# A change to a kernel

A Trainium2 kernel in Tile. Each change is traced through the code before it is run; then its result is given, and at the end why.

## The inputs

From the reference program:

~~~python
D_MODEL = 2048
BATCH = 1
SEQ = 512
DEPTH = 1
N_META = 16
CHUNK = 128
PAD = CHUNK - N_META
A_HEADS = 8
A_DK = 64
A_DV = 2 * A_DK
Q_W = A_HEADS * 2 * A_DK
V_W = A_HEADS * A_DV
D_SSM = D_MODEL
S_HEADDIM = 64
S_HEADS = D_SSM // S_HEADDIM
S_GROUPS = 4
S_HPG = S_HEADS // S_GROUPS
S_STATE = 128
S_CONV = 4
CONV_DIM = D_SSM + 2 * S_GROUPS * S_STATE
SPLIT_SIZES = [Q_W, Q_W, V_W, V_W, D_SSM, CONV_DIM, S_HEADS, D_MODEL, D_MODEL]
P_IN = sum(SPLIT_SIZES)
SPLIT_IDX = [int(v) for v in np.cumsum(SPLIT_SIZES)[:-1]]
EPS = 1e-6
NEG = -1e30
kernel_name = 'hybrid_diffattn_ssd_gated_merge'
_first_inputs = setup_inputs
_narrow_inputs = setup_inputs
~~~

The reference program's inputs, by name, type and shape:

~~~text
x: float32 [1, 512, 2048]
meta: float32 [16, 2048]
norm_g: float32 [1, 2048]
w_in: float32 [1, 2048, 13344]
conv_w: float32 [1, 4, 3072]
conv_b: float32 [1, 3072]
dt_bias: float32 [1, 32]
a_log: float32 [1, 32]
d_skip: float32 [1, 32]
ssm_norm_g: float32 [1, 2048]
lam_q1: float32 [1, 64]
lam_k1: float32 [1, 64]
lam_q2: float32 [1, 64]
lam_k2: float32 [1, 64]
subln_g: float32 [1, 128]
w_br_attn: float32 [1, 1024, 2048]
w_br_ssm: float32 [1, 2048, 2048]
w_out: float32 [1, 2048, 2048]
final_g: float32 [2048]
~~~

## The kernel

This version passes the check below. Parts that the changes do not touch are left out, as marked.

~~~python
from contextlib import ExitStack
import numpy as np
import concourse.bass as bass
import concourse.tile as tile
from concourse import mybir
from concourse._compat import with_exitstack
from concourse.masks import make_identity
F32 = mybir.dt.float32
F32R = mybir.dt.float32r
AF = mybir.ActivationFunctionType
ALU = mybir.AluOpType
PSUM = bass.MemoryType.PSUM
DRAM = bass.MemoryType.DRAM
P = 128
D = 2048
S = 512
M = 16
L = S + M
HL = L // 2
KT = D // P
NT = S // P
EPS = 1e-6
NH = 8
NG = 4
HPG = 8
LAM_INIT = 0.2
FAR = 1e33
MA_FIRST = 4
C_Q, C_K, C_V, C_G, C_Z, C_X = 0, 1024, 2048, 3072, 4096, 6144
C_B, C_C, C_DT, C_MA, C_MS = 8192, 8704, 9216, 9248, 11296
ORDER = ("P1", "P5", "P6", "P7", "P4", "P2", "P3")
K_IN = (list(range(8)), list(range(8, 16)))
K_ATT = ([0, 2, 4, 6], [1, 3, 5, 7])
K_SSM = ([4 * g + j for g in range(NG) for j in range(2)], [4 * g + 2 + j for g in range(NG) for j in range(2)])
def plan():
    def gate(name, i):
        return (name, i, "S", "in", [({"ma": C_MA, "ms": C_MS, "z": C_Z}[name] + 256 * i, 256)])
    jobs = [("ma", 0, "F", "in", [(C_MA, 256)]), ("dt", 0, "F", "dt", [(0, P)])]
    for h in range(NH):
        jobs.append(("qk", h, "S", "in", [(C_Q + P * h, P), (C_K + P * h, P)]))
        jobs.append(("vg", h, "S", "in", [(C_V + P * h, P), (C_G + P * h, P)]))
    jobs += [gate("ma", i) for i in range(1, MA_FIRST)]
    for g in range(NG):
        jobs.append(("bc", g, "S", "in", [(C_B + P * g, P), (C_C + P * g, P)]))
    for j in range(8):
        jobs.append(("xs", j, "S", "in", [(C_X + 256 * j, 256)]))
    rest = [("ma", i) for i in range(MA_FIRST, 8)] + [("ms", i) for i in range(8)]
    for g in range(NG):
        jobs += [gate("z", 2 * g), gate("z", 2 * g + 1)]
        for _ in range((2, 2, 2, 6)[g]):
            jobs.append(gate(*rest.pop(0)))
    for i in range(8):
        jobs.append(("ya", i, "F", "att", [(256 * i, 256)]))
    for i in range(8):
        jobs.append(("ys", i, "S", "ssm", [(256 * i, 256)]))
    for i in range(4):
        jobs.append(("out", i, "T", "out", [(512 * i, 512)]))
    return jobs
def halves(mat):
    return {"in": K_IN, "att": K_ATT, "ssm": K_SSM}[mat]
def pack_weights(mats):
    out = []
    for _, _, form, mat, cols in plan():
        w = mats[mat]
        w = np.concatenate([w[:, c:c + n] for c, n in cols], axis=1)
        w = w.reshape(-1, P, w.shape[1])
        if form == "S":
            k0, k1 = halves(mat)
            blocks = [w[k0, :, :P], w[k0, :, P:], w[k1, :, P:], w[k1, :, :P]]
            w = np.concatenate([b.transpose(1, 0, 2).reshape(P, -1) for b in blocks], axis=1)
            out.append(w.reshape(P, -1, 1024).transpose(1, 0, 2))
        else:
            kt = 1024 // w.shape[2]
            out.append(w.reshape(-1, kt, P, w.shape[2]).transpose(0, 2, 1, 3).reshape(-1, P, 1024))
    return np.ascontiguousarray(np.concatenate(out, axis=0))
@with_exitstack
def block_kernel(ctx, tc, t_in, out):
    nc = tc.nc
    act, dve, pool, pe, sp = nc.scalar, nc.vector, nc.gpsimd, nc.tensor, nc.sync
    wd = t_in["w_all"]
    jobs = plan()
    const = ctx.enter_context(tc.tile_pool(name="const", bufs=1))
    wp = ctx.enter_context(tc.tile_pool(name="wp", bufs=1))
    xb = ctx.enter_context(tc.tile_pool(name="xb", bufs=1))
    dram = ctx.enter_context(tc.tile_pool(name="dram", bufs=1, space=DRAM))
    pss = ctx.enter_context(tc.tile_pool(name="pss", bufs=1, space=PSUM))
    def side_ps():
        return pss.tile([P, 512], F32, tag="s", bufs=4, name="s_ps")
    def dense_ps():
        return psd.tile([P, 512], F32, tag="d", bufs=ps_bufs, name="d_ps")
    d_ths = dram.tile([KT, P, S], F32, name="d_ths")
    d_tha = dram.tile([KT, P, S], F32, name="d_tha")
    d_t1 = dram.tile([KT, P, S], F32, name="d_t1")
    d_yg = dram.tile([2, 2, P, 8, 256], F32, name="d_yg")
    d_oa = dram.tile([2, 2, P, 4, 256], F32, name="d_oa")
    d_acs = dram.tile([32, S], F32, name="d_acs")
    d_dt = dram.tile([32, L], F32, name="d_dt")
    d_x = dram.tile([24, P, L], F32, name="d_x")
    d_sz = dram.tile([KT, P, S], F32, name="d_sz")
    tiles_of = []
    n_tiles = 0
    for _, _, form, mat, _ in jobs:
        n = 2 if mat in ("att", "dt") else 8 if form == "T" else 4
        tiles_of.append(list(range(n_tiles, n_tiles + n)))
        n_tiles += n
    WB = 5
    wt = {}
    wstate = {"next": 0, "done": 0}
    def pump(most=1 << 30):
        while wstate["next"] < min(wstate["done"] + WB, n_tiles, most):
            i = wstate["next"]
            w = wp.tile([P, 1024], F32, tag="w", bufs=WB, name="w")
            sp.dma_start(w, wd[i])
            wt[i] = w
            wstate["next"] += 1
    def release(n=1):
        wstate["done"] += n
        pump()
    def split(src, n=512):
        h = wp.tile([P, 512], F32R, tag="wh", bufs=5, name="wh")
        l = wp.tile([P, 512], F32R, tag="wl", bufs=5, name="wl")
        act.activation(h[:, :n], src, AF.Copy)
        dve.tensor_tensor(l[:, :n], src, h[:, :n].bitcast(F32), ALU.subtract)
        return h, l
    def padd(dst, a, b):
        pool.tensor_tensor(dst, a, b, ALU.add)
    def psub(dst, a, b):
        pool.tensor_tensor(dst, a, b, ALU.subtract)
    def vsub(dst, a, b):
        dve.tensor_tensor(dst, a, b, ALU.subtract)
    def vadd(dst, a, b):
        dve.tensor_tensor(dst, a, b, ALU.add)
    def pmul(dst, a, b):
        pool.tensor_tensor(dst, a, b, ALU.mult)
    tasks, active = [], []
    pace = {"space": 4, "since": 1 << 30, "max": 3, "steps": 1}
    def run_side():
        pace["since"] += 1
        if tasks and len(active) < pace["max"] and pace["since"] >= pace["space"]:
            active.append(tasks.pop(0))
            pace["since"] = 0
        for g in list(active):
            if next(g, 0) is not None:
                active.remove(g)
    def drain():
        while tasks or active:
            run_side()
    xv = {}
    TOK = {"P1": "B11", "P5": "T1", "P6": "T2", "P7": "T3", "P4": "T4", "P2": "B21", "P3": "B22"}
    def strassen(ji, width, lo, dst, fin, add=None):
        mat = jobs[ji][3]
        kp = 4 if mat == "att" else 8
        nu = kp // 4
        st = {}
        add = add or padd
        def block(b, u):
            at = {"A11": 0, "A21": 1, "A22": 2, "A12": 3}[b] * nu + u
            return wt[tiles_of[ji][at // 2]][:, (at % 2) * 512:(at % 2 + 1) * 512]
        def sums(p, u):
            us = slice(u * 512, (u + 1) * 512)
            pump()
            if p == "P5":
                if u == 0:
                    st["S"] = wp.tile([P, 1024], F32, tag="S", bufs=1, name="S")
                padd(st["S"][:, us], block("A21", u), block("A22", u))
            elif p == "P6":
                psub(st["S"][:, us], st["S"][:, us], block("A11", u))
            elif p == "P7":
                psub(block("A21", u), block("A11", u), block("A21", u))
            elif p == "P3":
                psub(block("A12", u), block("A12", u), st["S"][:, us])
        def prep(p, u):
            pump()
            if p in ("P5", "P6"):
                return split(st["S"][:, u * 512:(u + 1) * 512])
            r = split(block({"P1": "A11", "P7": "A21", "P4": "A22", "P2": "A12", "P3": "A12"}[p], u))
            if u == nu - 1:
                release({"P7": 2, "P4": 1, "P3": 1}.get(p, 0))
            return r
        def ctile(tag):
            st[tag] = wp.tile([P, HL], F32, tag=tag, bufs=1, name=tag)
            return st[tag][:, :width]
        def quadrant(f, n, eng, a, b):
            d = dst(f, n)
            skip = width - d.shape[-1]
            eng(d, a[:, skip:width], b[:, skip:width])
            later(lambda: fin(f, n, d))
        def post(p, ps):
# ... lines 189 to 196 left out
            elif p == "P7":
                vadd(ctile("u3"), a, st["u2"][:, :width])
                quadrant(1, 1, add, st["u3"], st["c5"])
            elif p == "P4":
                quadrant(1, 0, vadd, a, st["u3"])
            elif p == "P2":
                quadrant(0, 0, vadd, a, st["c1"])
            else:
                quadrant(0, 1, vadd, a, st["u4"])
        def mm(p, u, h, l):
            if u == 0:
                st["ps"] = dense_ps()
            ps = st["ps"]
            xh, xl = xv[TOK[p]]
            for k in range(4):
                kk = 4 * u + k
                ks = slice(k * P, (k + 1) * P)
                for i, (a, x) in enumerate(((h, xh), (h, xl), (l, xh))):
                    pe.matmul(ps[:, :width], lhsT=a[:, ks], rhs=x[:, kk, lo:lo + width],
                              start=(kk == 0 and i == 0), stop=(kk == kp - 1 and i == 2))
            if u == nu - 1:
                later(lambda: post(p, ps))
        for p in ORDER:
            for u in range(nu):
                yield (lambda p=p, u=u: sums(p, u)), (lambda p=p, u=u: prep(p, u)), (lambda hl, p=p, u=u: mm(p, u, *hl))
    def plain(ji, evac, lo=0, width=256, banks=None):
        form, mat = jobs[ji][2], jobs[ji][3]
        nc_ = len(tiles_of[ji])
        st = {}
        def prep(c, u):
            pump()
            r = split(wt[tiles_of[ji][c]][:, u * 512:(u + 1) * 512])
            if u == 1:
                release(1)
            return r
        def tok(kk):
            if mat in ("att", "out"):
                return ("B11", "B12") if kk % 2 == 0 else ("B21", "B22"), kk // 2
            return ("B11", "B12") if kk < 8 else ("B21", "B22"), kk % 8
        def mm(c, u, h, l):
            first, last = c == 0 and u == 0, c == nc_ - 1 and u == 1
            if form == "T":
                if first:
                    st["b"] = [dense_ps() for _ in range(NT)]
                q, ki = tok(2 * c + u)
                for t in range(NT):
                    xh, xl = xv[q[t // 2]]
                    ts = slice(lo + (t % 2) * P, lo + (t % 2 + 1) * P)
                    for i, (a, b) in enumerate(((xh, h), (xl, h), (xh, l))):
                        pe.matmul(st["b"][t], lhsT=a[:, ki, ts], rhs=b,
                                  start=(first and i == 0), stop=(last and i == 2))
                    if last:
                        evac(t, st["b"][t])
                return
            nf = 1 if mat == "dt" else 2
            kt = 4 // nf
            if first:
                st["b"] = banks() if banks else [dense_ps() for _ in range(2 * nf)]
            for f in range(nf):
                for n in range(2):
                    b = st["b"][2 * f + n]
                    for k in range(kt):
                        q, ki = tok(2 * kt * c + kt * u + k)
                        xh, xl = xv[q[n]]
                        cs = slice(k * nf * P + f * P, k * nf * P + (f + 1) * P)
                        for i, (a, x) in enumerate(((h, xh), (h, xl), (l, xh))):
                            pe.matmul(b[:, :width], lhsT=a[:, cs], rhs=x[:, ki, lo:lo + width],
                                      start=(first and k == 0 and i == 0), stop=(last and k == kt - 1 and i == 2))
                    if last:
                        evac(f, n, b[:, :width])
        for c in range(nc_):
            for u in range(2):
                yield None, (lambda c=c, u=u: prep(c, u)), (lambda hl, c=c, u=u: mm(c, u, *hl))
    SUMS, LOOK = 2, 3
    summed, waiting, posts = [], [], []
    def later(fn, units=1):
        posts.append([units, fn])
    def run_posts():
        due, rest = [], []
        for e in posts:
            e[0] -= 1
            (rest if e[0] >= 0 else due).append(e)
        posts[:] = rest
        for _, fn in due:
            fn()
    def run_unit():
        hl, mm, beside, after = waiting.pop(0)
        mm(hl)
        run_posts()
        if after is not None:
            later(after, 6)
        if beside:
            for _ in range(pace["steps"]):
                run_side()
    def prepare():
        prep, *rest = summed.pop(0)
        waiting.append((prep(), *rest))
        if len(waiting) > LOOK:
            run_unit()
    def dense(units, beside=True, after=None, before=None):
        units = list(units)
        for i, (sums, prep, mm) in enumerate(units):
            if len(summed) >= SUMS:
                prepare()
            if before and i in before:
                before[i]()
            if sums:
                sums()
            summed.append((prep, mm, beside, after if i == len(units) - 1 else None))
    def flush_units():
        while summed:
            prepare()
        while waiting:
            run_unit()
    def flush():
        flush_units()
        while posts:
            run_posts()
    job_at = {(j[0], j[1]): ji for ji, j in enumerate(jobs)}
    def cload(name, shape, pl=None):
        t = (pl or const).tile(shape, F32, name=f"c_{name}")
        sp.dma_start(t, t_in[name])
        return t
    def xslot(pl, tag, shape):
        n = shape[0] * shape[1]
        t = pl.tile([P, 8 * (256 if pl is yp else HL)], F32R, tag=tag, bufs={"x": 8, "y": 6}[tag], name=tag)
        return t[:, :n].rearrange("p (k n) -> p k n", k=shape[0])
    def xsplit(dst, src, ks):
        h, l = dst
        act.activation(h[:, ks], src, AF.Copy)
        dve.tensor_tensor(l[:, ks], src, h[:, ks].bitcast(F32), ALU.subtract)
    gn = cload("norm_g", [P, KT])
    actx = ExitStack()
    yp = None
    ps_bufs = 3
    psd = actx.enter_context(tc.tile_pool(name="psd", bufs=1, space=PSUM))
    pso = actx.enter_context(tc.tile_pool(name="pso", bufs=1, space=PSUM))
    xt = actx.enter_context(tc.tile_pool(name="xt", bufs=1))
    gq = actx.enter_context(tc.tile_pool(name="gq", bufs=2))
    stx = ExitStack()
    st0 = stx.enter_context(tc.tile_pool(name="st0", bufs=1))
    for v in ("B11", "T1", "B22", "B21"):
        xv[v] = tuple(xslot(xb, "x", (8, HL)) for _ in range(2))
    for v in ("B12",):
        xv[v] = tuple(xslot(xt, "y", (8, HL)) for _ in range(2))
    quad = {}
    HK = (slice(0, 4), slice(4, 8))
    G = lambda v: gn[:, 0:8] if v[1] == "1" else gn[:, 8:16]
    def quad_load(pl, v, i, tag):
        q = pl.tile([P, 8, HL], F32, tag=tag, name=f"q_{v}")
        for ks in HK:
            sp.dma_start(q[:, ks], t_in["xT"][i, :, ks])
        return q
    for i, v in enumerate(("B11", "B12", "B22", "B21")):
        quad[v] = quad_load(st0, v, i, "q" + v)
        pump(i + 1)
    def gmul(eng, v, ks):
        q = quad[v][:, ks]
        g4 = G(v)[:, ks].unsqueeze(2).to_broadcast([P, 4, HL])
        if eng is act:
            for k in range(ks.start, ks.stop):
                act.activation(quad[v][:, k], quad[v][:, k], AF.Copy, scale=G(v)[:, k:k + 1])
        elif eng is pool:
            pmul(q, q, g4)
        else:
            dve.tensor_tensor(q, q, g4, ALU.mult)
    q11, q12, q22, q21 = (quad[v] for v in ("B11", "B12", "B22", "B21"))
    def raw(v, ks, eng):
        gmul(eng, v, ks)
        xsplit(xv[v], quad[v][:, ks], ks)
    def x_pair(va, vb, ks, ea, eb):
        raw(va, ks, ea)
        raw(vb, ks, eb)
    def x_t(v, d, p, m, eng):
        for ks in HK:
            eng.tensor_tensor(d[:, ks], p[:, ks], m[:, ks], ALU.subtract)
            xsplit(xv[v], d[:, ks], ks)
    ident = const.tile([P, P], F32, name="ident")
    make_identity(nc, ident)
    mhalf = const.tile([P, 8], F32, name="mhalf")
    pool.memset(mhalf, -0.5)
    rb = const.tile([P, 2, HL], F32, name="rb")
    r5 = const.tile([P, NT + 1], F32, name="r5")
    rh5 = const.tile([P, NT + 1], F32, name="rh5")
    ss = const.tile([P, NT + 1, 2], F32, name="ss")
    s5 = const.tile([P, NT + 1], F32, name="s5")
    nlam = const.tile([P, 1], F32, name="nlam")
    ls = const.tile([P, 2], F32, name="ls")
    gat = cload("subln_g", [P, 1])
    def token_scale():
        dve.memset(ss, 0.0)
        for t in range(NT):
            xw = xslot(xt, "y", (1, D))[:, 0].bitcast(F32)
            sp.dma_start(xw, t_in["x"][t * P:(t + 1) * P])
            for i in range(2):
                act.activation(xw[:, 1024 * i:1024 * (i + 1)], xw[:, 1024 * i:1024 * (i + 1)], AF.Square,
                               accum_out=ss[:, t, i:i + 1])
        for i in range(2):
            xw = wp.tile([P, 1024], F32, tag="S", bufs=1, name="S")[:M]
            sp.dma_start(xw, t_in["meta"][:, 1024 * i:1024 * (i + 1)])
            act.activation(xw, xw, AF.Square, accum_out=ss[:M, NT, i:i + 1])
        dve.tensor_reduce(s5, ss, mybir.AxisListType.X, ALU.add)
        dve.tensor_scalar(s5, s5, 1.0 / D, EPS, ALU.mult, ALU.add)
        pool.tensor_tensor(r5, s5, mhalf[:, :NT + 1], ALU.pow)
        dve.tensor_scalar(rh5, r5, 0.5, None, ALU.mult)
        ps = side_ps()
        for t in range(NT):
# ... lines 404 to 406 left out
        ps = side_ps()
        pe.matmul(ps[:, :M], lhsT=r5[:M, NT:NT + 1].to_broadcast([M, P]), rhs=ident[:M, :M],
                  start=True, stop=True)
        act.activation(rb[:, :, :8], ps[:, :M].rearrange("p (n t) -> p n t", n=2), AF.Copy)
        lv = st0.tile([P, 4, 64], F32, name="lv")
        sp.dma_start(lv, t_in["lam"])
        for i in range(2):
            dve.tensor_tensor(lv[:, i, :], lv[:, 2 * i, :], lv[:, 2 * i + 1, :], ALU.mult)
        dve.tensor_reduce(ls, lv[:, 0:2, :], mybir.AxisListType.X, ALU.add)
        act.activation(ls, ls, AF.Exp)
        dve.scalar_tensor_tensor(nlam, ls[:, 1:2], -LAM_INIT, ls[:, 0:1], ALU.add, ALU.subtract)
        dve.tensor_scalar(gat, gat, 0.5 * (1.0 - LAM_INIT), None, ALU.mult)
    def rbr(n):
        return rb[:, n, 8:]
    def to_natural(dst, d, n):
        pmul(dst[:, 8 * n:8 * n + 8], d[:, :8], rb[:, n, :8])
        pmul(dst[:, M + 256 * n:M + 256 * (n + 1)], d[:, 8:], rb[:, n, 8:])
    def gate_job(name, idx, spill):
        th = {}
        def dst(f, n):
            if f not in th:
                th[f] = gq.tile([P, S], F32, tag="gth", bufs=2, name="gth")
            return th[f][:, 256 * n:256 * (n + 1)]
        def fin(f, n, d):
            def squash():
                act.activation(d, d, AF.Tanh, scale=0.5)
                act.activation(d, d, AF.Copy, bias=1.0)
                if (f, n) in ((1, 0), (0, 1)):
                    sp.dma_start(spill[2 * idx + f], th[f])
            pmul(d, d, rbr(n))
            later(squash, 3)
        return strassen(job_at[name, idx], 256, 8, dst, fin, vadd)
    def copy_out(f, n, b):
        if n == 0:
            gath[f] = gq.tile([P, S], F32, tag="gth", bufs=2, name="gth")
        d = gath[f][:, 256 * n:256 * (n + 1)]
        if f == 0:
            act.activation(d, b, AF.Copy)
        else:
            dve.tensor_copy(d, b)
        def squash():
            act.activation(d, d, AF.Tanh, scale=0.5)
            act.activation(d, d, AF.Copy, bias=1.0)
            if n == 1:
                sp.dma_start(d_tha[f], gath[f])
        later(lambda: pmul(d, d, rbr(n)), 12)
        later(squash, 15)
    gath = {}
    dense(plain(job_at["ma", 0], copy_out, 8, 256, lambda: [dense_ps() for _ in range(3)] + [side_ps()]), before={
        0: lambda: x_pair("B11", "B12", HK[0], dve, act), 1: lambda: x_pair("B11", "B12", HK[1], dve, act),
        2: lambda: x_pair("B21", "B22", HK[0], dve, act), 3: lambda: x_pair("B21", "B22", HK[1], dve, act),
        4: lambda: x_t("T1", q11, q12, q11, dve),
        5: token_scale})
    dtc = st0.tile([P, L], F32, tag="xh", name="xh")[:32]
    def dt_out(f, n, b):
        act.activation(dtc[:, HL * n:HL * (n + 1)], b[:32], AF.Copy)
        def scaled():
            d = dtc[:, HL * n:HL * (n + 1)]
            dve.tensor_tensor(d, d, rb[:32, n], ALU.mult)
            sp.dma_start(d_dt[:, 8 * n:8 * n + 8], d[:, :8])
            sp.dma_start(d_dt[:, M + 256 * n:M + 256 * (n + 1)], d[:, 8:])
        later(scaled, 14)
    def late(v, d, p, m, eng):
        xv[v] = tuple(xslot(xt, "y", (8, HL)) for _ in range(2))
        x_t(v, d, p, m, eng)
    dense(plain(job_at["dt", 0], dt_out, 0, HL), before={
        0: lambda: late("T2", q11, q22, q11, dve), 1: lambda: late("T3", q12, q22, q12, pool)})
    flush_units()
    late("T4", q11, q21, q11, dve)
# ... lines 476 to 478 left out
    ab = atx.enter_context(tc.tile_pool(name="att", bufs=2))
    tb = ab.tile([P, 912], F32, tag="tb", bufs=1, name="tb")
# ... lines 481 to 484 left out
    def qk_job(hd, qT, kT):
        scale = -0.125 * 2.0 ** (hd + 1)
        def dst(f, n):
            if f == 0:
                return qT[:, 256 * n:256 * (n + 1)]
            return ab.tile([P, HL], F32, tag="ct", bufs=2, name="ct")
        def fin(f, n, d):
            if f == 0:
                dve.scalar_tensor_tensor(d, d, scale, rbr(n), ALU.mult, ALU.mult)
            else:
                to_natural(kT, d, n)
        return strassen(job_at["qk", hd], HL, 0, dst, fin)
    def vg_job(hd, vT, sg):
        def dst(f, n):
            if f == 1:
                return sg[:, 256 * n:256 * (n + 1)]
            return ab.tile([P, HL], F32, tag="ct", bufs=2, name="ct")
        def fin(f, n, d):
            if f == 1:
                th = ab.tile([P, 256], F32, tag="gt", bufs=2, name="gt")
                pmul(d, d, rbr(n))
                later(lambda: act.activation(th, d, AF.Tanh, scale=0.5), 3)
                later(lambda: dve.scalar_tensor_tensor(d, th, 1.0, d, ALU.add, ALU.mult), 4)
                return
            to_natural(vT, d, n)
        return strassen(job_at["vg", hd], HL, 0, dst, fin)
    def attn_rows(hd, i, qT, kT, vt, hs):
# ... lines 512 to 514 left out
        to = P * (3 - i)
        if i == 0:
            hs["sm"] = ab.tile([P, 2, NT], F32, tag="sm", bufs=2, name="sm")
            hs["o"] = pso.tile([P, NT, P], F32, tag="o", bufs=1, name="o_ps")
        sm, o_ps = hs["sm"], hs["o"]
        mn = ab.tile([P, 4], F32, tag="mn", bufs=3, name="mn")
        pr, pq = [], {}
        def scores(m):
            ms = slice(64 * m, 64 * m + 64)
            pq[m] = [side_ps()[:, :n0], side_ps()[:, :n - n0] if n > n0 else None]
            pe.matmul(pq[m][0], lhsT=qT[ms, i * P:(i + 1) * P], rhs=kT[ms, :n0], start=True, stop=True)
            if n > n0:
                pe.matmul(pq[m][1], lhsT=qT[ms, i * P:(i + 1) * P], rhs=kT[ms, n0:n], start=True, stop=True)
        def biased(m):
            s_ = ab.tile([P, L], F32, tag="sc", bufs=SC, name="sc")
            dve.tensor_tensor_reduce(out=s_[:, :n0], in0=pq[m][0], in1=tb[:, to:to + n0], scale=1.0,
                                     scalar=FAR, op0=ALU.add, op1=ALU.min, accum_out=mn[:, m:m + 1])
            if n > n0:
                dve.tensor_tensor_reduce(out=s_[:, n0:n], in0=pq[m][1], in1=tb[:, to + n0:to + n], scale=1.0,
                                         scalar=FAR, op0=ALU.add, op1=ALU.min, accum_out=mn[:, 2 + m:3 + m])
            pr.append(s_)
# ... lines 536 to 554 left out
        cc = ab.tile([P, 1], F32, tag="cc", bufs=2, name="cc")
# ... lines 556 to 560 left out
        at = ab.tile([P, 4, P], F32, tag="at", bufs=1, name="at")
        ax = ab.tile([M, P], F32, tag="ax", bufs=1, name="ax")
        ps = side_ps()
# ... lines 564 to 575 left out
    def attn_out(hd, sg, hs):
        for _ in range(4):
            yield
        sm, o_ps = hs["sm"], hs["o"]
        ssq = ab.tile([P, NT], F32, tag="ssq", bufs=2, name="ssq")
        r0 = ab.tile([P, NT], F32, tag="r0", bufs=2, name="r0")
        og = ab.tile([P, NT, P], F32, tag="og", bufs=1, name="og")
# ... lines 583 to 594 left out
        ps = side_ps()
# ... lines 596 to 601 left out
    def v_tokens(vT, vt):
        ps = side_ps()
        for j in range(4):
            pe.transpose(ps[:, j * P:(j + 1) * P], vT[:, j * P:(j + 1) * P], ident)
        px = side_ps()
        pe.transpose(px[:M, :P], vT[:, 4 * P:], ident)
        yield
        act.activation(vt[:, 0:4, :], ps, AF.Copy)
        act.activation(vt[:M, 4, :], px[:M, :P], AF.Copy)
        yield
    SC = 2
    def head_tasks(hd, qT, kT, vT, vt, sg):
        hs = {}
        tasks.append(v_tokens(vT, vt))
        for i in range(NT):
            tasks.append(attn_rows(hd, i, qT, kT, vt, hs))
        tasks.append(attn_out(hd, sg, hs))
    for hd in range(NH):
        qT = ab.tile([P, S], F32, tag="qT", bufs=2, name="qT")
        kT = ab.tile([P, L], F32, tag="kT", bufs=2, name="kT")
        vT = ab.tile([P, L], F32, tag="vT", bufs=1, name="vT")
        vt = ab.tile([P, 5, P], F32, tag="vt", bufs=2, name="vt")
        sg = ab.tile([P, S], F32, tag="sg", bufs=2, name="sg")
        dense(qk_job(hd, qT, kT))
        dense(vg_job(hd, vT, sg), after=lambda a=(hd, qT, kT, vT, vt, sg): head_tasks(*a))
# ... lines 627 to 631 left out
    with tc.tile_pool(name="conv", bufs=2) as sb:
# ... lines 633 to 636 left out
        def conv(raw, ft):
            v = sb.tile([P, L], F32, tag="cv", bufs=3, name="cv")
            th = sb.tile([P, L], F32, tag="cth", bufs=2, name="cth")
            def taps():
                for j in (2, 1, 0):
                    dve.scalar_tensor_tensor(v, raw[:, j:j + L], cw[:, ft, j:j + 1], v, ALU.mult, ALU.add)
            def gated():
                dve.scalar_tensor_tensor(v, th, 1.0, v, ALU.add, ALU.mult)
                sp.dma_start(d_x[ft], v)
            act.activation(v, raw[:, 3:3 + L], AF.Identity, scale=cw[:, ft, 3:4], bias=cb[:, ft:ft + 1])
            later(taps)
            later(lambda: act.activation(th, v, AF.Tanh), 2)
            later(gated, 3)
        def conv_job(ji, fts):
            raws = {}
            def dst(f, n):
                return sb.tile([P, HL], F32, tag="ct", bufs=3, name="ct")
            def fin(f, n, d):
                if f not in raws:
                    raws[f] = sb.tile([P, L + 3], F32, tag="raw", bufs=3, name="raw")
                    pool.memset(raws[f][:, 0:3], 0.0)
                to_natural(raws[f][:, 3:], d, n)
                if (f, n) in ((1, 0), (0, 1)):
                    later(lambda: conv(raws[f], fts[f]), 2)
            return strassen(ji, HL, 0, dst, fin)
        for g in range(NG):
            dense(conv_job(job_at["bc", g], [16 + g, 20 + g]))
        for j in range(8):
            dense(conv_job(job_at["xs", j], [2 * j, 2 * j + 1]))
        flush()
    sctx = ExitStack()
    ssc = sctx.enter_context(tc.tile_pool(name="ssc", bufs=1))
    sb = sctx.enter_context(tc.tile_pool(name="ssd", bufs=2))
    tri = ssc.tile([P, P], F32, name="tri")
    pool.memset(tri, 1.0)
    pool.affine_select(out=tri, in_=tri, compare_op=ALU.is_ge, fill=0.0, base=0,
                       pattern=[[1, P]], channel_multiplier=-1)
    ones = ssc.tile([P, 1], F32, name="ones")
    pool.memset(ones, 1.0)
    gss = cload("ssm_g", [P, KT], ssc)
    dtb = cload("dt_bias", [P, 32], ssc)
    al = cload("a_log", [P, 32], ssc)
    dsk = cload("d_skip", [P, KT], ssc)
    dtx = sb.tile([P, 8 * P], F32, tag="mm", bufs=2, name="mm")[:32, :L]
    sp.dma_start(dtx, d_dt)
    dtk = ssc.tile([P, 5, 32], F32, name="dtk")
    acs = ssc.tile([P, 5, 32], F32, name="acs")
    eac = ssc.tile([P, 5, 32], F32, name="eac")
    dec = ssc.tile([P, 5, 32], F32, name="dec")
    dds = ssc.tile([P, 5, 32], F32, name="dds")
    x5, e5, s5_, q5 = eac, dec, dds, acs
    dve.memset(x5, 0.0)
    ps = side_ps()
    pe.transpose(ps[:M, 0:32], dtx[:, :M], ident[:32, :32])
    for c in range(NT):
        pe.transpose(ps[:, 32 * (c + 1):32 * (c + 2)], dtx[:, M + c * P:M + (c + 1) * P], ident[:32, :32])
    dve.tensor_tensor(x5[:M, 0, :], ps[:M, 0:32], dtb[:M], ALU.add)
    dve.tensor_tensor(x5[:, 1:, :], ps[:, 32:160].rearrange("p (c h) -> p c h", c=NT),
                      dtb.unsqueeze(1).to_broadcast([P, NT, 32]), ALU.add)
    act.activation(e5, x5, AF.Abs)
    act.activation(e5, e5, AF.Exp, scale=-1.0)
    dve.tensor_scalar(s5_, e5, 2.0, None, ALU.add)
    dve.reciprocal(s5_, s5_)
    dve.tensor_tensor(s5_, s5_, e5, ALU.mult)
# ... lines 701 to 713 left out
    ps = side_ps()
# ... lines 715 to 722 left out
    ps = side_ps()
    for c in range(NT):
        pe.transpose(ps[:32, c * P:(c + 1) * P], acs[:, c + 1, :], ident)
    acT = sb.tile([P, 8 * P], F32, tag="mm", bufs=2, name="mm")[:32, :S]
    act.activation(acT, ps[:32, :], AF.Copy)
    sp.dma_start(d_acs, acT)
    def z_job(idx):
        th, sz = {}, {}
        def dst(f, n):
            if f not in sz:
                sz[f] = gq.tile([P, S], F32, tag="gth", bufs=2, name="gth")
            return sz[f][:, 256 * n:256 * (n + 1)]
        def fin(f, n, d):
            t = sb.tile([P, 256], F32, tag="zt", bufs=1, name="zt")
            def gated():
                dve.scalar_tensor_tensor(d, t, 1.0, d, ALU.add, ALU.mult)
                if (f, n) in ((1, 0), (0, 1)):
                    sp.dma_start(d_sz[2 * idx + f], sz[f])
            dve.scalar_tensor_tensor(d, d, 0.5, rbr(n), ALU.mult, ALU.mult)
            later(lambda: act.activation(t, d, AF.Tanh), 2)
            later(gated, 3)
        return strassen(job_at["z", idx], 256, 8, dst, fin, vadd)
    def ssd_group(g):
        hs = slice(g * HPG, (g + 1) * HPG)
        fs_ = slice(4 * g, 4 * g + 4)
        def bc(ap2):
            return ap2.unsqueeze(2).to_broadcast([ap2.shape[0], HPG, 64])
        def v3(ap2):
            return ap2.rearrange("p (h d) -> p h d", h=HPG)
        def load(c):
# ... lines 753 to 755 left out
            r["x"] = sb.tile([P, 4, P], F32, tag="lx", bufs=2, name="lx")
            r["bc"] = sb.tile([P, 2, P], F32, tag="lb", bufs=2, name="lb")
# ... lines 758 to 760 left out
            if c > 0:
                r["mm"] = sb.tile([P, HPG, P], F32, tag="mm", bufs=2, name="mm")
# ... lines 763 to 765 left out
        def chunk(c):
# ... lines 767 to 784 left out
            xc = sb.tile([P, 512], F32, tag="xc", bufs=1, name="xc")
            act.activation(xc[:n], ps[:n], AF.Copy)
            if c < NT:
                btok = sb.tile([P, P], F32, tag="btok", bufs=1, name="btok")
                act.activation(btok[:n], pb[:n, 0:P], AF.Copy)
            if c > 0:
                cbm = sb.tile([P, P], F32, tag="cbm", bufs=1, name="cbm")
                dve.tensor_tensor(cbm, pb[:, P:2 * P], tri, ALU.mult)
                xdt = sb.tile([P, 512], F32, tag="xdt", bufs=1, name="xdt")
# ... lines 794 to 800 left out
            if c < NT:
                xdd = sb.tile([P, 512], F32, tag="xdd", bufs=1, name="xdd")
# ... lines 803 to 808 left out
            if c > 0:
                gz = sb.tile([P, 4, P], F32, tag="lz", bufs=2, name="lz")
# ... lines 811 to 814 left out
            if c < NT:
                st_ps = side_ps()
                pe.matmul(st_ps, lhsT=btok[:n], rhs=xdd[:n], start=True, stop=True)
                s_new = sb.tile([P, 512], F32, tag="state", bufs=2, name="state")
# ... lines 819 to 822 left out
            if c > 0:
                y = sb.tile([P, 512], F32, tag="y", bufs=1, name="y")
# ... lines 825 to 851 left out
            pq = pso.tile([P, P], F32, tag="o", bufs=1, name="n_ps")
            pe.matmul(pq[:, 0:1], lhsT=y[:, :P], rhs=ones, start=True, stop=True)
            yield
            sq = sb.tile([P, 1], F32, tag="sq", bufs=2, name="sq")
# ... lines 856 to 858 left out
            pr = pso.tile([P, P], F32, tag="o", bufs=1, name="n_ps")
# ... lines 860 to 871 left out
    def att_quarter(v):
        s_ = xslot(xb, "x", (8, 256))
        xatt[v] = (s_[:, 0:4], s_[:, 4:8])
        for o in (slice(0, 2), slice(2, 4)):
            xsplit(xatt[v], oq[v][:, o], o)
# ... lines 877 to 887 left out
    yst = actx.enter_context(tc.tile_pool(name="yst", bufs=1))
    for v, (kh, t) in (("B11", (0, 0)), ("B12", (0, 1)), ("B21", (1, 0)), ("B22", (1, 1))):
        oq[v] = yst.tile([P, 4, 256], F32, name=f"oq{v}")
        sp.dma_start(oq[v], d_oa[kh, t])
    name, i = rest[-1]
    dense(gate_job(name, i, d_ths), before={8 + j: (lambda v=v: att_quarter(v))
                                            for j, v in enumerate(("B11", "B12", "B21", "B22"))})
# ... lines 895 to 898 left out
    psd = ctx.enter_context(tc.tile_pool(name="psd2", bufs=1, space=PSUM))
    yp = ctx.enter_context(tc.tile_pool(name="yp", bufs=1))
    gp = ctx.enter_context(tc.tile_pool(name="gp", bufs=2))
    def mtile(name):
        return yp.tile([P, 8, 256], F32, tag="m", bufs=4, name=name)
    def ya_job(idx):
        t = {}
        def evac(f, n, b):
            if n == 0:
                t[f] = gp.tile([P, S], F32, tag=("cth", "cv")[idx % 2], bufs=2, name="cth")
                sp.dma_start(t[f], d_tha[2 * idx + f])
            d = t[f][:, 256 * n:256 * (n + 1)]
            dve.tensor_tensor(d, b, d, ALU.mult)
            if n == 1:
                sp.dma_start(d_t1[2 * idx + f], t[f])
        return plain(job_at["ya", idx], evac)
    def ys_job(idx, mq):
        t = {}
        def dst(f, n):
            if f not in t:
                t[f] = (gp.tile([P, S], F32, tag="cth", bufs=2, name="cth"),
                        gp.tile([P, S], F32, tag="cv", bufs=2, name="cv"))
                sp.dma_start(t[f][0], d_ths[2 * idx + f])
                sp.dma_start(t[f][1], d_t1[2 * idx + f])
            return mq[f, n][:, idx]
        def fin(f, n, d):
            ns = slice(256 * n, 256 * (n + 1))
            pmul(d, d, t[f][0][:, ns])
            vadd(d, d, t[f][1][:, ns])
        return strassen(job_at["ys", idx], 256, 0, dst, fin, vadd)
    xy = {v: tuple(xslot(yp, "y", (8, 256)) for _ in range(2)) for v in ("B11", "T1", "T2")}
    def ssm_operands():
        parts = [slice(0, 4), slice(4, 8)]
        qs = []
        for kh, t in ((0, 0), (0, 1), (1, 1), (1, 0)):
            qs.append(mtile("yq"))
            for o in parts:
                sp.dma_start(qs[-1][:, o], d_yg[kh, t][:, o])
                yield
        y11, y12, y22, y21 = qs
        for v, d, (p, m) in (("B11", y11, (None, None)), ("T1", y11, (y12, y11)), ("T2", y11, (y22, y11)),
                             ("T3", y12, (y22, y12)), ("T4", y11, (y21, y11)), ("B21", y21, (None, None)),
                             ("B22", y22, (None, None))):
            if v not in xy:
                xy[v] = tuple(xslot(xb, "x", (8, 256)) for _ in range(2))
            for o in parts:
                if p is not None:
                    (psub if v in ("T3", "T2") else vsub)(d[:, o], p[:, o], m[:, o])
                xsplit(xy[v], d[:, o], o)
                yield
    prep_ys = ssm_operands()
    tasks.append(prep_ys)
    for i in range(8):
        dense(ya_job(i))
    flush()
    drain()
    xv.update(xy)
    mq = {fn: mtile(f"mq{fn[0]}{fn[1]}") for fn in ((1, 1), (1, 0), (0, 0), (0, 1))}
    merged = {}
    def merged_parts(v, *parts):
        if v not in merged:
            merged[v] = tuple(xslot(xb, "x", (8, 256)) if v == "B22" else xslot(yp, "y", (8, 256))
                              for _ in range(2))
        m = mq[int(v[1]) - 1, int(v[2]) - 1]
        for o in parts:
            xsplit(merged[v], m[:, o], o)
    QV = ("B11", "B12", "B21", "B22")
    early = {7 + 2 * j: (lambda v=v: merged_parts(v, slice(0, 3), slice(3, 6))) for j, v in enumerate(QV)}
    for i in range(8):
        dense(ys_job(i, mq), before=early if i == 7 else None)
    flush()
    for k in (6, 7):
        for v in QV:
            merged_parts(v, slice(k, k + 1))
    xv.update(merged)
    fgs = xb.tile([P, 8 * HL], F32R, tag="x", bufs=8, name="fg")
    fg = fgs[:, :D].bitcast(F32)
    sp.dma_start(fg, t_in["final_g"])
    res = [yp.tile([P, D], F32, tag="m", bufs=4, name=f"res{t}") for t in range(NT)]
    fs = [gp.tile([P, 4], F32, tag=f"fs{t}", bufs=1, name=f"fs{t}") for t in range(NT)]
    fr = [gp.tile([P, 1], F32, tag=f"fr{t}", bufs=1, name=f"fr{t}") for t in range(NT)]
    def out_job(idx):
        cs = slice(idx * 512, (idx + 1) * 512)
        def evac(t, b):
            xr = gp.tile([P, 512], F32, tag="cth", bufs=2, name="xr")
            sp.dma_start(xr, t_in["x"][t * P:(t + 1) * P, cs])
            dve.scalar_tensor_tensor(res[t][:, cs], b, 0.5, xr, ALU.mult, ALU.add)
            act.activation(xr, res[t][:, cs], AF.Square, accum_out=fs[t][:, idx:idx + 1])
            if idx == 3:
                dve.tensor_reduce(fr[t], fs[t], mybir.AxisListType.X, ALU.add)
                dve.tensor_scalar(fr[t], fr[t], 1.0 / D, EPS, ALU.mult, ALU.add)
                pool.tensor_tensor(fr[t], fr[t], mhalf[:, 0:1], ALU.pow)
                for j in range(4):
                    js = slice(j * 512, (j + 1) * 512)
                    dve.scalar_tensor_tensor(res[t][:, js], res[t][:, js], fr[t], fg[:, js], ALU.mult, ALU.mult)
                    sp.dma_start(out[t * P:(t + 1) * P, js], res[t][:, js])
        return evac
    for i in range(4):
        dense(plain(job_at["out", i], out_job(i)))
    flush()
def _laid_out(inp):
    a = {k: np.asarray(v) for k, v in inp.items()}
    w_in = a["w_in"][0]
    x = a["x"][0]
    hT = [np.concatenate([a["meta"][8 * n:8 * n + 8], x[256 * n:256 * n + 256]], axis=0).T.reshape(KT, P, HL)
          for n in range(2)]
    xT = np.stack([hT[n][k:k + 8].transpose(1, 0, 2) for k, n in ((0, 0), (0, 1), (8, 1), (8, 0))])
    o = {
        "w_all": pack_weights({"in": w_in, "dt": np.pad(w_in[:, C_DT:C_DT + 32], ((0, 0), (0, P - 32))), "att": a["w_br_attn"][0], "ssm": a["w_br_ssm"][0], "out": a["w_out"][0]}),
        "xT": xT,
        "x": x,
        "meta": a["meta"],
        "norm_g": a["norm_g"][0].reshape(KT, P).T,
        "conv_w": a["conv_w"][0].reshape(4, 24, P).transpose(2, 1, 0),
        "conv_b": a["conv_b"][0].reshape(24, P).T,
        "dt_bias": np.broadcast_to(a["dt_bias"][0], (P, 32)),
        "a_log": np.broadcast_to(a["a_log"][0], (P, 32)),
        "d_skip": np.repeat(a["d_skip"][0], 64).reshape(KT, P).T,
        "ssm_g": a["ssm_norm_g"][0].reshape(KT, P).T,
        "subln_g": a["subln_g"][0].reshape(P, 1),
        "lam": np.broadcast_to(np.stack([a["lam_q1"][0], a["lam_k1"][0], a["lam_q2"][0], a["lam_k2"][0]]), (P, 4, 64)),
        "final_g": np.broadcast_to(a["final_g"], (P, D)),
    }
    return {k: np.ascontiguousarray(v) for k, v in o.items()}
def kernel(**inputs):
    import concourse.bacc as bacc
    from concourse.bass_utils import run_bass_kernel_spmd
    nc = bacc.Bacc("TRN2", target_bir_lowering=False, num_devices=1)
    arrays, t_in = {}, {}
    for name, a in _laid_out(inputs).items():
        arrays[f"in_{name}"] = a
        t_in[name] = nc.dram_tensor(f"in_{name}", a.shape, mybir.dt.from_np(a.dtype), kind="ExternalInput").ap()
    out = nc.dram_tensor("out_0", (S, D), F32, kind="ExternalOutput").ap()
    with tile.TileContext(nc, schedule_with_timeline_sim=True) as tc:
        block_kernel(tc, t_in, out)
    r = run_bass_kernel_spmd(nc, [arrays], core_ids=[0])
    return r.results[0]["out_0"].reshape(1, S, D)
~~~

## The check

Each version is built for the chip and then run in the instruction-level simulator with its race detector on. The run must end, and the outputs must be finite and agree with the reference within bounds. A version can fail by a data race, a semaphore race, a deadlock, NaN or inf, wrong values, a read of memory that it has not written, or a refusal by the build. The simulator fills memory that was never written with NaN and refuses most reads of bytes that still belong to an earlier tile. Tile gives a tile its slot at its first write; tiles of one tag take their slots in the order in which the code first writes them, while other ready work may be reordered; a deadlock over slots is found when the kernel is built. The race detector takes semaphore waits and drains, with what follows from them, as order. Queue order serves between TensorE's matmuls and transposes, except in the row-tile case below; on another engine it does not order a compute instruction's write after an earlier compute instruction's read, whatever the distance. It also counts as data races, when nothing orders them, two engines on one PSUM bank and 32-partition quadrant, reads included; two matmuls from different row tiles of one tiling mode into one bank and quadrant; and two Pool instructions in which different Q7 cores both read or both write the same 16 partitions, the cores being counted from each operand's start partition. A wait on an engine's compute instruction covers its earlier compute instructions. Most reads of SBUF or PSUM bytes last written under another tensor's name are refused, padding included.

## Change 1, to the kernel above

~~~diff
--- before.py
+++ after.py
@@ -19,6 +19,7 @@
 HL = L // 2
 KT = D // P
 NT = S // P
+OUT = (KT, P, S)
 EPS = 1e-6
 NH = 8
 NG = 4
@@ -31,6 +32,7 @@
 ORDER = ("P1", "P5", "P6", "P7", "P4", "P2", "P3")
 K_IN = (list(range(8)), list(range(8, 16)))
 K_ATT = ([0, 2, 4, 6], [1, 3, 5, 7])
+K_OUT = (list(range(0, KT, 2)), list(range(1, KT, 2)))
 K_SSM = ([4 * g + j for g in range(NG) for j in range(2)], [4 * g + 2 + j for g in range(NG) for j in range(2)])
 def plan():
     def gate(name, i):
@@ -53,11 +55,11 @@
         jobs.append(("ya", i, "F", "att", [(256 * i, 256)]))
     for i in range(8):
         jobs.append(("ys", i, "S", "ssm", [(256 * i, 256)]))
-    for i in range(4):
-        jobs.append(("out", i, "T", "out", [(512 * i, 512)]))
+    for i in range(8):
+        jobs.append(("out", i, "S", "out", [(256 * i, 256)]))
     return jobs
 def halves(mat):
-    return {"in": K_IN, "att": K_ATT, "ssm": K_SSM}[mat]
+    return {"in": K_IN, "att": K_ATT, "ssm": K_SSM, "out": K_OUT}[mat]
 def pack_weights(mats):
     out = []
     for _, _, form, mat, cols in plan():
@@ -100,7 +102,7 @@
     tiles_of = []
     n_tiles = 0
     for _, _, form, mat, _ in jobs:
-        n = 2 if mat in ("att", "dt") else 8 if form == "T" else 4
+        n = 2 if mat in ("att", "dt") else 4
         tiles_of.append(list(range(n_tiles, n_tiles + n)))
         n_tiles += n
     WB = 5
@@ -220,7 +222,7 @@
             for u in range(nu):
                 yield (lambda p=p, u=u: sums(p, u)), (lambda p=p, u=u: prep(p, u)), (lambda hl, p=p, u=u: mm(p, u, *hl))
     def plain(ji, evac, lo=0, width=256, banks=None):
-        form, mat = jobs[ji][2], jobs[ji][3]
+        mat = jobs[ji][3]
         nc_ = len(tiles_of[ji])
         st = {}
         def prep(c, u):
@@ -230,24 +232,11 @@
                 release(1)
             return r
         def tok(kk):
-            if mat in ("att", "out"):
+            if mat == "att":
                 return ("B11", "B12") if kk % 2 == 0 else ("B21", "B22"), kk // 2
             return ("B11", "B12") if kk < 8 else ("B21", "B22"), kk % 8
         def mm(c, u, h, l):
             first, last = c == 0 and u == 0, c == nc_ - 1 and u == 1
-            if form == "T":
-                if first:
-                    st["b"] = [dense_ps() for _ in range(NT)]
-                q, ki = tok(2 * c + u)
-                for t in range(NT):
-                    xh, xl = xv[q[t // 2]]
-                    ts = slice(lo + (t % 2) * P, lo + (t % 2 + 1) * P)
-                    for i, (a, b) in enumerate(((xh, h), (xl, h), (xh, l))):
-                        pe.matmul(st["b"][t], lhsT=a[:, ki, ts], rhs=b,
-                                  start=(first and i == 0), stop=(last and i == 2))
-                    if last:
-                        evac(t, st["b"][t])
-                return
             nf = 1 if mat == "dt" else 2
             kt = 4 // nf
             if first:
@@ -373,6 +362,8 @@
             xsplit(xv[v], d[:, ks], ks)
     ident = const.tile([P, P], F32, name="ident")
     make_identity(nc, ident)
+    ones = const.tile([P, 1], F32, name="ones")
+    pool.memset(ones, 1.0)
     mhalf = const.tile([P, 8], F32, name="mhalf")
     pool.memset(mhalf, -0.5)
     rb = const.tile([P, 2, HL], F32, name="rb")
@@ -430,7 +421,7 @@
         def fin(f, n, d):
             def squash():
                 act.activation(d, d, AF.Tanh, scale=0.5)
-                act.activation(d, d, AF.Copy, bias=1.0)
+                act.activation(d, d, AF.Copy, scale=0.5, bias=0.5)
                 if (f, n) in ((1, 0), (0, 1)):
                     sp.dma_start(spill[2 * idx + f], th[f])
             pmul(d, d, rbr(n))
@@ -446,7 +437,7 @@
             dve.tensor_copy(d, b)
         def squash():
             act.activation(d, d, AF.Tanh, scale=0.5)
-            act.activation(d, d, AF.Copy, bias=1.0)
+            act.activation(d, d, AF.Copy, scale=0.5, bias=0.5)
             if n == 1:
                 sp.dma_start(d_tha[f], gath[f])
         later(lambda: pmul(d, d, rbr(n)), 12)
@@ -671,8 +662,6 @@
     pool.memset(tri, 1.0)
     pool.affine_select(out=tri, in_=tri, compare_op=ALU.is_ge, fill=0.0, base=0,
                        pattern=[[1, P]], channel_multiplier=-1)
-    ones = ssc.tile([P, 1], F32, name="ones")
-    pool.memset(ones, 1.0)
     gss = cload("ssm_g", [P, KT], ssc)
     dtb = cload("dt_bias", [P, 32], ssc)
     al = cload("a_log", [P, 32], ssc)
@@ -954,47 +943,82 @@
     drain()
     xv.update(xy)
     mq = {fn: mtile(f"mq{fn[0]}{fn[1]}") for fn in ((1, 1), (1, 0), (0, 0), (0, 1))}
-    merged = {}
-    def merged_parts(v, *parts):
-        if v not in merged:
-            merged[v] = tuple(xslot(xb, "x", (8, 256)) if v == "B22" else xslot(yp, "y", (8, 256))
-                              for _ in range(2))
-        m = mq[int(v[1]) - 1, int(v[2]) - 1]
+    m11, m12, m21, m22 = mq[0, 0], mq[0, 1], mq[1, 0], mq[1, 1]
+    xo = {}
+    def out_operand(v, *parts):
+        if v not in xo:
+            xo[v] = tuple(xslot(yp, "y", (8, 256)) if v in ("B11", "T1", "T2") else xslot(xb, "x", (8, 256))
+                          for _ in range(2))
+        d, p, m = {"B11": (m11, None, None), "T1": (m11, m12, m11), "T2": (m11, m22, m11),
+                   "T3": (m12, m22, m12), "T4": (m11, m21, m11), "B21": (m21, None, None),
+                   "B22": (m22, None, None)}[v]
         for o in parts:
-            xsplit(merged[v], m[:, o], o)
-    QV = ("B11", "B12", "B21", "B22")
-    early = {7 + 2 * j: (lambda v=v: merged_parts(v, slice(0, 3), slice(3, 6))) for j, v in enumerate(QV)}
+            if p is not None:
+                (psub if v in ("T2", "T3") else vsub)(d[:, o], p[:, o], m[:, o])
+            xsplit(xo[v], d[:, o], o)
+    most, tail = (slice(0, 3), slice(3, 6)), (slice(6, 8),)
+    early = {7 + 2 * j: (lambda v=v: out_operand(v, *most)) for j, v in enumerate(("B11", "T1", "T2", "T3"))}
     for i in range(8):
         dense(ys_job(i, mq), before=early if i == 7 else None)
     flush()
-    for k in (6, 7):
-        for v in QV:
-            merged_parts(v, slice(k, k + 1))
-    xv.update(merged)
-    fgs = xb.tile([P, 8 * HL], F32R, tag="x", bufs=8, name="fg")
-    fg = fgs[:, :D].bitcast(F32)
-    sp.dma_start(fg, t_in["final_g"])
-    res = [yp.tile([P, D], F32, tag="m", bufs=4, name=f"res{t}") for t in range(NT)]
-    fs = [gp.tile([P, 4], F32, tag=f"fs{t}", bufs=1, name=f"fs{t}") for t in range(NT)]
-    fr = [gp.tile([P, 1], F32, tag=f"fr{t}", bufs=1, name=f"fr{t}") for t in range(NT)]
+    def late_operands(*vs):
+        for v in vs:
+            out_operand(v, *(tail if v in ("B11", "T1", "T2", "T3") else (slice(0, 4), slice(4, 8))))
+            xv[v] = xo[v]
+    fg = cload("final_g", [P, KT], gp)
+    sqa = gp.tile([P, 2, 256], F32, tag="cv", bufs=2, name="sqa")
+    sqs = gp.tile([P, 2, 256], F32, tag="cv", bufs=2, name="sqs")
+    pool.memset(sqa, 0.0)
+    res = []
     def out_job(idx):
-        cs = slice(idx * 512, (idx + 1) * 512)
-        def evac(t, b):
-            xr = gp.tile([P, 512], F32, tag="cth", bufs=2, name="xr")
-            sp.dma_start(xr, t_in["x"][t * P:(t + 1) * P, cs])
-            dve.scalar_tensor_tensor(res[t][:, cs], b, 0.5, xr, ALU.mult, ALU.add)
-            act.activation(xr, res[t][:, cs], AF.Square, accum_out=fs[t][:, idx:idx + 1])
-            if idx == 3:
-                dve.tensor_reduce(fr[t], fs[t], mybir.AxisListType.X, ALU.add)
-                dve.tensor_scalar(fr[t], fr[t], 1.0 / D, EPS, ALU.mult, ALU.add)
-                pool.tensor_tensor(fr[t], fr[t], mhalf[:, 0:1], ALU.pow)
-                for j in range(4):
-                    js = slice(j * 512, (j + 1) * 512)
-                    dve.scalar_tensor_tensor(res[t][:, js], res[t][:, js], fr[t], fg[:, js], ALU.mult, ALU.mult)
-                    sp.dma_start(out[t * P:(t + 1) * P, js], res[t][:, js])
-        return evac
-    for i in range(4):
-        dense(plain(job_at["out", i], out_job(i)))
+        xr = []
+        for f in range(2):
+            xr.append(gp.tile([P, 2, 256], F32, tag="cth", bufs=2, name="xr"))
+            h, k = divmod(2 * idx + f, 8)
+            for n in range(2):
+                sp.dma_start(xr[f][:, n], t_in["xT"][{0: n, 1: 3 - n}[h], :, k, 8:])
+        def dst(f, n):
+            if len(res) <= idx // 2:
+                res.append(yp.tile([P, 4, S], F32, tag="m", bufs=4, name="res"))
+            return res[-1][:, 2 * (idx % 2) + f, 256 * n:256 * (n + 1)]
+        def fin(f, n, d):
+            ft = 2 * idx + f
+            sq = sqs[:, (f + n) % 2]
+            ends = idx == 7 and f == 0
+            add = vadd if ends else padd
+            def summed():
+                add(sqa[:, n], sqa[:, n], sq)
+                act.activation(d, d, AF.Copy, scale=fg[:, ft:ft + 1])
+                if ends:
+                    final(n)
+            add(d, d, xr[f][:, n])
+            later(lambda: act.activation(sq, d, AF.Square), 2)
+            later(summed, 3)
+        return strassen(job_at["out", idx], 256, 0, dst, fin, vadd)
+    def final(n):
+        fr = gp.tile([P, 2], F32, tag="fr", bufs=2, name="fr")
+        rf = gp.tile([P, 256], F32, tag="rf", bufs=1, name="rf")
+        ps = side_ps()
+        for j in range(2):
+            pe.matmul(ps[:, j:j + 1], lhsT=sqa[:, n, j * P:(j + 1) * P], rhs=ones, start=True, stop=True)
+        dve.tensor_scalar(fr, ps[:, 0:2], 1.0 / D, EPS, ALU.mult, ALU.add)
+        pool.tensor_tensor(fr, fr, mhalf[:, 0:2], ALU.pow)
+        def spread():
+            pb = side_ps()
+            for j in range(2):
+                pe.matmul(pb[:, j * P:(j + 1) * P], lhsT=fr[:, j:j + 1].to_broadcast([P, P]), rhs=ident,
+                          start=True, stop=True)
+            act.activation(rf, pb[:, :256], AF.Copy)
+            ns = slice(256 * n, 256 * (n + 1))
+            for q, (a, b, eng) in ((0, (0, 2, pool)), (1, (0, 4, dve)), (0, (2, 4, pool)), (2, (0, 4, dve)),
+                                   (3, (0, 4, dve))):
+                r = res[q][:, a:b, ns]
+                eng.tensor_tensor(r, r, rf.unsqueeze(1).to_broadcast([P, b - a, 256]), ALU.mult)
+                sp.dma_start(out[4 * q + a:4 * q + b, :, ns].rearrange("f p t -> p f t"), r)
+        later(spread, 2)
+    early = {0: ("B11", "T1"), 1: ("T2",), 2: ("T3",), 3: ("T4",), 5: ("B21",), 7: ("B22",)}
+    for i in range(8):
+        dense(out_job(i), before={k: (lambda v=v: late_operands(*v)) for k, v in early.items()} if i == 0 else None)
     flush()
 def _laid_out(inp):
     a = {k: np.asarray(v) for k, v in inp.items()}
@@ -1017,7 +1041,7 @@
         "ssm_g": a["ssm_norm_g"][0].reshape(KT, P).T,
         "subln_g": a["subln_g"][0].reshape(P, 1),
         "lam": np.broadcast_to(np.stack([a["lam_q1"][0], a["lam_k1"][0], a["lam_q2"][0], a["lam_k2"][0]]), (P, 4, 64)),
-        "final_g": np.broadcast_to(a["final_g"], (P, D)),
+        "final_g": a["final_g"].reshape(KT, P).T,
     }
     return {k: np.ascontiguousarray(v) for k, v in o.items()}
 def kernel(**inputs):
@@ -1028,8 +1052,8 @@
     for name, a in _laid_out(inputs).items():
         arrays[f"in_{name}"] = a
         t_in[name] = nc.dram_tensor(f"in_{name}", a.shape, mybir.dt.from_np(a.dtype), kind="ExternalInput").ap()
-    out = nc.dram_tensor("out_0", (S, D), F32, kind="ExternalOutput").ap()
+    out = nc.dram_tensor("out_0", OUT, F32, kind="ExternalOutput").ap()
     with tile.TileContext(nc, schedule_with_timeline_sim=True) as tc:
         block_kernel(tc, t_in, out)
     r = run_bass_kernel_spmd(nc, [arrays], core_ids=[0])
-    return r.results[0]["out_0"].reshape(1, S, D)
+    return np.ascontiguousarray(r.results[0]["out_0"].reshape(D, S).T).reshape(1, S, D)
~~~

### Trace

1. The diff in order.
 - `OUT`, `K_OUT`, `plan`, `halves`: the out matrix becomes eight "S" jobs of 256 columns with k halves of even and odd tiles.
 - `tiles_of`: 4 tiles per out job.
 - `plain`: the "T" form is removed.
 - `ones`: moves to pool `const`.
 - Gates: `scale=0.5, bias=0.5` in place of `bias=1.0`, in `gate_job` and `copy_out`.
 - `out_operand` and `late_operands`: seven operands in tags "y" (6 slots) and "x" (8 slots).
 - `final_g` becomes [P, KT] in `gp`; `sqa`, `sqs` use tag "cv"; `xr` uses "cth"; `res` uses "m".
 - `final`: PSUM tag "s"; SBUF tags "fr", "rf".
 - The output is feature-major and is transposed on the host.

2. Weights. 2048 rows by 256 columns give w of shape (16, 128, 256). Form "S" makes four blocks of 8 x 128 = 1024 columns, so 4 tiles per job, 32 in all. Before, 4 jobs of 8 tiles also gave 32. `kp = 4 if mat == "att" else 8` gives 8 and nu 2. `block` places A21 at 2..3, that is tile 1, as packed. `release` gives 2+1+1 = 4. Consistent.

3. Does K_OUT match the rows of m? `mq[f, n][:, idx]` holds feature tile 2*idx+f, so f=0 holds even tiles and f=1 odd tiles. B11 = m[0,0], B12 = m[0,1], B21 = m[1,0], B22 = m[1,1]; K_OUT[0] is even. This pairs.

4. Scaling. Old: gates were 2·sigmoid, and out used 0.5. New: tanh(x/2)·0.5+0.5 = sigmoid, and the residual adds d unscaled. Both spills, `d_tha` and `d_ths`, go through the altered squash. The factor agrees.

5. Strassen operands. The `ssm_operands` table: T1 = y12−y11 into y11, T2 = y22−(T1), T3 = y22−y12 into y12, T4 = y21−T2 into y11. The new table has the same signs and destinations. The order within one part is B11 split, T1, T2, then T3, and T4 after T2. With `most` at units 7, 9, 11, 13 of the last ys job, and `tail` later, each slice meets the same order. T4 and B21, B22 are done whole, in `slice(0,4), slice(4,8)`, after the T2 and T3 tails. At before-index 0: B11, T1 tails; 1: T2; 2: T3; 3: T4; 5: B21; 7: B22. B22 reads m22, not overwritten; T2 and T3 only read it. T4 reads m21 unchanged.

6. Are idx 0..5 of m final when `early` reads them? With ys job 7 at unit 7, the posts of job 5 must be written earlier in code. Job 6's last unit is summed at the end; before job 7 unit 7, the pipeline holds SUMS 2 and LOOK 3, so job 6 units have run by about unit 5. B11's early touches ks 0..5, which are jobs 0 to 5. Those are a full job of 14 units back. Closed. Tail 6..7 follows `flush()`.

7. Operands versus consumption. ORDER has two units per product: P1 units 0,1; P5 2,3; P6 4,5; P7 6,7; P4 8,9; P2 10,11; P3 12,13. `xv[TOK[p]]` is looked up in `mm`. After unit i is appended, at most 2+3 units remain pending, so at the before-call of i the earliest unrun unit is about i−5. Unit 0 (P1, B11) runs after index 5. T1 for unit 2 is set at 0. T2 (unit 4) is set at 1. T3 (unit 6) at 2, T4 (8) at 3, B21 (10) at 5, B22 (12) at 7. All are set ahead.

8. Slots of "y": 6 slots. `xy` B11, T1, T2 hold three pairs = 6. New B11, T1, T2 take the same six in the order written. B11 new is first written at ys job 7 unit 7: its slots are those of xy B11, last read by P1 of job 7 (units 0,1). At index 7, `dense` first calls `prepare` if summed has 2, so units 0,1 must be issued: appended 7 units (0..6), summed holds 1 after prepare, waiting 3 at most, so the units run are 7−1−3 = 3, that is 0,1,2. P1's last read is unit 1. Good. T1 at index 9: units run = 5 (0..4); P5 is units 2,3. T2 at 11: run 7 (0..6); P6 is 4,5. T3 at 13 uses "x".

9. Slots of "x": 8. `ssm_operands` allocates T3, T4, B21, B22 in that order: 8 allocations. xatt's four took one slot each earlier, and xb's B11, T1's peers before. Tag "x" rotates: T3 new takes a slot pair released earliest. At 13, run 9 (0..8), P7 being units 6,7. If it takes old T3's pair, that is read out. T4 new at out index 3 follows `flush()`, when all ys matmuls are issued. The old tile `fgs` is gone. Does `mm` in job 7 still read `xv` of old operands? Yes, `xv` is only changed in `late_operands`, after flush. Good.

10. Tile "m": 4 slots. After `yq` four tiles, `mq` four take them; then `res` quarters take them again. mq order of creation is (1,1), (1,0), (0,0), (0,1); first writes follow strassen: P7 quadrant (1,1), P4 (1,0), P2 (0,0), P3 (0,1). First `res` tile is written at out job 0's P7 post (1,1). Its slot is mq(1,1) = m22, whose last reader is the B22 split at index 7. When does post P7 of job 0 occur? Unit 7 is mm'd at about index 12, after index 7. Good: B22 is written in code before. `res` 1 is first written in job 2. `res` 2, 3 take m11 and m12, long since read. Size: [P,4,512] = 2048 floats = 8x256. Fits.

11. `res` is indexed by `res[-1]` in `dst`. Job idx's quadrants write while `len(res) <= idx // 2` is false until job 2's first post. Could job 1's last post (P3) come after job 2's first `dst`? Posts run in unit order; job 2's P7 is later. Closed. `d` is captured per call for fin.

12. "cth" has 2 slots: old ys jobs used `t[f][0]` there; xr now takes two per job, loaded when `out_job(idx)` is called. `dense(out_job(1))` writes xr DMAs at the call, before job 0's posts have run: up to five units of job 0 are pending. Is this a deadlock? xr of job 1, f=0 needs a slot held by job 0's xr tiles, whose readers are job 0's fins.

13. Those fins are (1,1),(1,0),(0,0),(0,1); the f=0 ones come from P2 and P3, units 10..13. When `out_job(1)` is called, 14 units have been appended, with 2+3 left pending, so units 0..8 have run. The fins reading xr[0] of job 0 are therefore not yet traced when job 1's xr[0] first write is traced. Is the release of the first tile computed from all accessors, as the later ones are traced too? The release depends on all accessors, so the slot is freed once job 0's late fins run. Then the question is a cycle: job 1's `sp.dma_start(xr[0])` waits for fins that are later in code. The fins need matmuls, weight tiles for job 0 units 9..13 already requested by `pump`. WB is 5 and four tiles make a job.

14. Is the DMA on `sp` ahead of something job 0 needs? The scheduler allots slots as ready work appears, and other ready work may be reordered; tiles of one tag keep a fixed order. Job 0's rest needs wt tiles 0..3 of its own, pumped earlier (`wstate["done"] + 5`). After P7's release of 2 (unit 7 prepared), tiles are all requested: done+5 exceeds job 0's four. These DMAs precede the xr DMAs in code. The remaining fins need "wh"/"wl" slots, "d" banks, `c` tiles, "cv" (fixed sqa, sqs), `res`, none behind xr of job 1. So no cycle is seen on sp.

15. Does `gate`-era `ys_job` do likewise? There `t[f]` is written in `dst`, so the tile pattern differs. But here is `out_job` a plain function, not a generator? It returns strassen(...), so loads occur at the call. For job 0 they come after `flush()`; cth then frees from ys. "cv": sqa and sqs each 512 floats, equal to [P,S]; two slots, both kept to the end. Nothing else in "cv" follows.

16. xr contents: xT index 0=(B11), 1=(B12), 2=B22, 3=B21. h=0: n; h=1: 3−n gives n=0→3 (k 8, n 0), n=1→2. Correct. `8:` skips meta. xT is read raw from DRAM, never overwritten.

17. Squares: `sqs[:, (f + n) % 2]`: (1,1)→0, (1,0)→1, (0,0)→0, (0,1)→1. The Square is at post+2 units and the sum at +3, within the fin's later chain. P7 post at unit 7, P4 at 9: 2 units apart; P2 11, P3 13; next job's P7 at 21. Slot 0: squared about 3 units after P7 and added one later; reused by P2 four units later. In-program order, Tile's dependencies hold. `sqa` starts at 0.

18. Ending: for idx 7, f=0, n=0 is P2 and n=1 is P3; `final(n)` follows the add of that n. For n=0 all of (f=1,n=0) came from P4, earlier. `final(0)` scales res columns of n=0: the `act` scale by fg of every ft was traced already; the last one, ft=14, precedes `final`. (1,0) ft=15 is earlier. Good. fg [P,1] scale and gamma layout `reshape(KT, P).T` match.

19. `final` matmul: lhsT [feature 128, token 128], rhs ones [P,1] gives token sums. fr broadcast lhsT [K=token, M=128] with ident gives fr[token] on each column. Pow on Pool reads SBUF only. `side_ps` is from `pss`, still open. `rf` has bufs=1; the second write waits for the first's readers, all traced in the same spread. Fits.

20. Output: `out[4q+a:4q+b, :, ns]` rearranged "f p t -> p f t" is DRAM-side; r is [P, b−a, 256]. Quarter 0 is 0:2 and 2:4; all covered. Three-dim broadcast `rf.unsqueeze(1)` matches. The host reshape (D,S).T is right.

21. `add = vadd` in strassen for width 256, `quadrant` writes d with skip 0. `out` "lo" 0; operands [P,8,256]. `ones` in `const` is read in `ssd_group`, written at start; 4 bytes moved. `cload("final_g", .., gp)`: gp has bufs=2 and a new tag of 64 bytes. gp adds rf 1 KiB and small items, less fs/fr. The total cannot be formed. Bodies of `post` and `token_scale` are partly left out; the printed quadrant calls fit.

22. Weighing: the riskiest new access is the xr load at the `out_job` call, ahead of its slot's last readers in code. The slot is granted at first write, and "tiles of one tag are first written in the order"; if the tracker allows accessors of the older tile after the newer's first write, it waits and completes. The weight DMAs that job 0 still needs stand earlier, which closes the cycle. The forecast is a pass, with slot deadlock as the chief doubt.

Verdict before the run: it passes the check (chance of passing: 70 in 100).

### Result

The version passed the check.

## Why change 1 passed

A near version read memory that it had not written, or went out of bounds:

~~~text
RuntimeError: Attempt to read data for sbuf tensor res_21120 (id: 3223) accessed memory that's potentially conflicting with
  - mq01_18860 (line 892, id: 2875)
~~~

From that version to this one:

~~~diff
--- before.py
+++ after.py
@@ -972,6 +972,4 @@
     res = []
     def out_job(idx):
-        if idx % 2 == 0:
-            res.append(yp.tile([P, 4, S], F32, tag="m", bufs=4, name="res"))
         xr = []
         for f in range(2):
@@ -981,4 +979,6 @@
                 sp.dma_start(xr[f][:, n], t_in["xT"][{0: n, 1: 3 - n}[h], :, k, 8:])
         def dst(f, n):
+            if len(res) <= idx // 2:
+                res.append(yp.tile([P, 4, S], F32, tag="m", bufs=4, name="res"))
             return res[-1][:, 2 * (idx % 2) + f, 256 * n:256 * (n + 1)]
         def fin(f, n, d):
~~~

It could most easily have broken in which `res` tile a late quadrant lands in, since `dst` returns `res[-1]` and runs in posts. When `out_job(2)` is called, 28 units have been appended and 5 are pending, so job 1 has run units 0 to 8. Of its four posts that write a quadrant, only P7's, for (1,1), has run.

The near version appended in the body of `out_job` at `if idx % 2 == 0:`. Job 1's quadrants (1,0), (0,0) and (0,1) then went to the second tile. In the first tile, row 2 and the first half of row 3 were never written as `res`. `final` reads that tile's rows 2 to 4 in `(0, (2, 4, pool))`. The message fits: a read of `res_21120` found bytes still belonging to `mq01_18860`. The later tiles had no such gap. In the second, job 1's strays filled row 2 and the first half of row 3, and job 3's own (1,1) filled the rest; the third and fourth were filled in the same way. So the tile is the first; the message does not name the reading instruction.

Here `if len(res) <= idx // 2:` stands in `dst`. Posts run in unit order, so job 2's first `dst`, from its P7, follows job 1's last, from P3. The deciding rule comes from the code (`later`, `res[-1]`); the message and the check's ownership rule make it visible.

On a chip. No chip run of this version is shown, and a pass in the simulator leaves that open.

The trace in hindsight. Step 11 decided it: it asked about exactly this order and closed it correctly.

Step 10, "Its slot is mq(1,1) = m22", is false by the message: the tile read lies in mq01's bytes, m12, whose last use is T3 at index 2. Its "`res` 2, 3 take m11 and m12" falls with it, since the first `res` tile holds m12's slot to the end. The conclusion stands, as P7's post runs at index 13.

Step 7, "about i−5", should be i−4, and unit 0 runs at index 5, just before that index's call; every operand is still set ahead.

Step 12, "before job 0's posts have run", is too wide: at the call of `out_job(1)` P7's post has run, at unit 8. None of job 0's fins has, so the readers of its `xr` are still untraced, as step 13 needs.

Step 17, "squared about 3 units after P7", is 6: P7 ends at unit 7, post at 8, fin at 10, square at 13, sum at 14. P2's square is at 17, so reuse holds.

The pass settles the slot deadlock doubt of steps 12 to 14, whose closing leaned on scheduler behaviour. Step 21 left the space total and hidden `post` lines open; the pass settles both for the check.

To carry over. When a deferred callback picks its tile through shared state such as `res[-1]`, count how many units are still pending when that state is advanced. Advance it in the callback's own order, not at the call that sets up the next job.
